# A change to a kernel

A Trainium2 kernel in raw Bass. Each change is traced through the code before it is run; then its result is given, and at the end why.

## The inputs

From the reference program:

~~~python
D_MODEL = 2048
BATCH = 1
SEQ = 256
DEPTH = 1
MEM_LEN = 256
EPS = 1e-6
SG_CHUNK = 128
SG_GROUPS = 8
SG_WIDTH = D_MODEL // 2
SG_GROUP_DIM = SG_WIDTH // SG_GROUPS
GLA_HEADS = 4
GLA_DK = D_MODEL // 2
GLA_DV = D_MODEL
GLA_HEAD_K = GLA_DK // GLA_HEADS
GLA_HEAD_V = GLA_DV // GLA_HEADS
GLA_GATE_RANK = 16
GLA_TAU = 16.0
GLA_CHUNK = 64
GLA_LOG_DECAY_MIN = -1.0
XA_HEADS = 4
XA_HEAD_DIM = 128
XA_WIDTH = XA_HEADS * XA_HEAD_DIM
D_FF = 5632
CONV_WIDTH = 3
IN_SPLITS = (2 * SG_WIDTH, GLA_DK, GLA_DK, GLA_DV, GLA_DV, GLA_GATE_RANK, D_MODEL, D_MODEL)
N_IN = 2 * SG_WIDTH + 2 * GLA_DK + 2 * GLA_DV + GLA_GATE_RANK + 2 * D_MODEL
CHUNK = 64
D_MIX = D_MODEL
ATTN_WIDTH = D_MIX // 2
SSD_WIDTH = D_MIX - ATTN_WIDTH
ATTN_HEAD_DIM = 128
ATTN_Q_HEADS = ATTN_WIDTH // ATTN_HEAD_DIM
ATTN_KV_HEADS = 2
ROPE_THETA = 500000.0
ROPE_PARTIAL_DIV = 4
IDX_HEADS = 16
IDX_HEAD_DIM = 64
IDX_TOPK_MAX = 256
Q_BLOCK = 128
SSD_HEAD_DIM = 64
SSD_HEADS = SSD_WIDTH // SSD_HEAD_DIM
def setup_inputs(seed=0):
    out = dict(first_inputs(seed))
    for name, value in second_inputs(seed + 1).items():
        if name != "x":
            out[name + "_2"] = value
    return out
def setup_inputs(seed=0):
    import zlib
    import numpy as np
    out = dict(_drawn_inputs(seed))
    spreads = {}
    factors = {'conv_b_2': 8.0, 'd_skip_2': 8.0, 'ssd_norm_w_2': 3.147, 'ln_b_2': 5.571, 'sg_ln_b': 2.875}
    for name, (base, spread) in spreads.items():
        noise = np.random.default_rng([zlib.crc32(name.encode()), seed]).standard_normal(out[name].shape)
        drawn = base * np.exp(spread * noise) if base else spread * noise
        out[name] = __import__('jax').numpy.asarray(drawn.astype(out[name].dtype))
    for name, factor in factors.items():
        out[name] = (out[name] * factor).astype(out[name].dtype)
    return out
~~~

## The kernel

This version passes the check below. Parts that the changes do not touch are left out, as marked.

~~~python
import math
import numpy as np
import concourse.bass as bass
from concourse import mybir
F = mybir.dt.float32
R = mybir.dt.float32r
ALU = mybir.AluOpType
ACT = mybir.ActivationFunctionType
AX = mybir.AxisListType
SEQ = 256
D = 2048
KC = D // 128
FF = 5632
EPS = 1e-6
LN_EPS = 1e-5
# ... lines 16 to 32 left out
        half = rot // 2
        inv = np.float32(500000.0) ** (-np.arange(half, dtype=np.float32) * np.float32(2.0) / np.float32(rot))
# ... lines 35 to 39 left out
def build(nc, I, cst_d, out_d):
    engines = ("pe", "dve", "act", "pool", "sp")
    queue = {e: [] for e in engines}
    sem = {e: nc.alloc_semaphore("s_" + e) for e in engines}
# ... lines 44 to 51 left out
    def put(e, fn, waits, signal=True):
        todo = []
        for s, n in tokens(waits):
            if seen[e].get(s.num, 0) < n:
                seen[e][s.num] = n
                todo.append((s, n))
        if signal:
            count[e] += 1
        queue[e].append((todo, fn, signal))
        return (sem[e], count[e]) if signal else None
    def tt(out, a, b, op, *w):
        return put("dve", lambda e: e.tensor_tensor(out, a, b, op), w)
    def ts(out, a, s1, op0, s2, op1, *w):
        if op1 is None:
            return put("dve", lambda e: e.tensor_scalar(out, a, s1, None, op0), w)
        return put("dve", lambda e: e.tensor_scalar(out, a, s1, s2, op0, op1), w)
    def stt(out, a, s, b, op0, op1, *w):
        return put("dve", lambda e: e.scalar_tensor_tensor(out=out, in0=a, scalar=s, in1=b, op0=op0, op1=op1), w)
# ... lines 70 to 73 left out
    def recip(out, a, *w):
        return put("dve", lambda e: e.reciprocal(out, a), w)
    def reduce(out, a, op, *w):
        return put("dve", lambda e: e.tensor_reduce(out, a, AX.X, op), w)
    def act(out, a, func, *w, bias=0.0, scale=1.0, accum=None):
        if accum is None:
            return put("act", lambda e: e.activation(out, a, func, bias=bias, scale=scale), w)
        return put("act", lambda e: e.activation(out, a, func, bias=bias, scale=scale, accum_out=accum), w)
    last_junk = {}
    def square(junk, a, accum, *w):
        t = act(junk, a, ACT.Square, w, last_junk.get(junk.name), accum=accum)
        last_junk[junk.name] = t
        return t
    def mm(out, l, r, start, stop, *w, sig=False, share=False):
        return put("pe", lambda e: e.matmul(out, l, r, start=start, stop=stop, skip_group_check=share), w, sig)
    def tr(out, a, *w, sig=False):
        return put("pe", lambda e: e.transpose(out, a, ident), w, sig)
    def load(e, out, src, *w):
        nsem[0] += 1
        s = nc.alloc_semaphore(f"s_ld{nsem[0]}")
        put(e, lambda g: g.dma_start(out, src).then_inc(s, 16), w, False)
# ... lines 95 to 101 left out
    RAW, SPL, XT, A, B, C, G, DD, M, K0 = 0, 24, 72, 104, 120, 128, 148, 164, 180, 196
# ... lines 103 to 105 left out
    xth = at(XT, [128, KC, 256], R)
    xtl = at(XT + 16, [128, KC, 256], R)
    cst = at(K0, [128, C_END])
    ident = cst[:, C_ID:C_ID + 128]
# ... lines 110 to 114 left out
    VT = at(K0 + 4, [128, 6 * 128])
# ... lines 116 to 118 left out
    dg = at(K0 + 9.25, [128, 256])
# ... lines 120 to 130 left out
    def small(n):
        used[0] += n
        assert used[0] <= 256
        return st[:, used[0] - n:used[0]]
    ps = [[nc.alloc_psum_tensor(f"ps{s}{b}", [128, 512], F)[:, :] for b in range(2)] for s in range(2)]
    ms = [nc.alloc_psum_tensor(f"pm{b}", [128, 512], F)[:, :] for b in range(4)]
    mfree = [[], [], [], []]
    mnext = [0]
    def bank():
        b = mnext[0] % 4
        mnext[0] += 1
        return b, ms[b], mfree[b]
    def v3(ap, n):
# ... lines 144 to 153 stand in the diff
        hooks.setdefault((name, unit), []).append(fn)
    def run():
        units = []
        for gi, g in enumerate(groups):
            k = 0
            ui = 0
            while k < g["kcs"]:
                nk = min(g["chunk"], g["kcs"] - k)
                units.append((gi, ui, k, nk))
                k += nk
                ui += 1
        n_units = len(units)
        raw_sem = [nc.alloc_semaphore(f"s_raw{i}") for i in range(3)]
        raw_cnt = [0, 0, 0]
        landed, hi, lo, done = {}, {}, {}, {}
        set_free = [[], []]
        def dma(n):
            gi, ui, k, nk = units[n]
# ... lines 172 to 177 left out
            k0 = g["k_off"] + k
            for c0, c in g["cols"]:
                src = g["w"][k0 * 128:(k0 + nk) * 128, c0:c0 + c].rearrange("(k p) c -> p k c", p=128)
                d = dst[:, :, o:o + c]
                put("sp", lambda e, d=d, src=src, s=s: e.dma_start(d, src).then_inc(raw_sem[s], 16), w, False)
# ... lines 183 to 185 left out
        def split_hi(n):
            gi, ui, k, nk = units[n]
            s = n % 3
            m = nk * sum(c for _, c in groups[gi]["cols"])
            hi[n] = act(wh[s][:, 0:m], raw[s][:, 0:m], ACT.Copy, landed[n], done.get(n - 3))
        def split_lo(n):
            gi, ui, k, nk = units[n]
            s = n % 3
            m = nk * sum(c for _, c in groups[gi]["cols"])
            lo[n] = tt(wl[s][:, 0:m], raw[s][:, 0:m], wh[s][:, 0:m].bitcast(F), ALU.subtract,
                       landed[n], hi[n], done.get(n - 3))
        def products(n):
            gi, ui, k, nk = units[n]
            g = groups[gi]
            s = n % 3
            pset = ps[gi % 2]
            nc_ = sum(c for _, c in g["cols"])
            h3 = wh[s][:, 0:nk * nc_].rearrange("p (k c) -> p k c", c=nc_)
            l3 = wl[s][:, 0:nk * nc_].rearrange("p (k c) -> p k c", c=nc_)
            w = [hi[n], lo[n]]
            if ui == 0:
                w += [set_free[gi % 2]]
            last_unit = k + nk == g["kcs"]
            toks = []
# ... lines 210 to 215 stand in the diff
                    if g["kind"] == "tok":
                        xs_ = slice(b * 128, b * 128 + 128)
                        trio = [(g["xh"][:, kg, xs_], h3[:, kk, :]), (g["xh"][:, kg, xs_], l3[:, kk, :]),
                                (g["xl"][:, kg, xs_], h3[:, kk, :])]
                        for q, (l, r) in enumerate(trio):
                            tok = mm(pset[b][:, 0:nc_], l, r, kg == 0 and q == 0, kg == g["kcs"] - 1 and q == 2, w,
                                     sig=final and q == 2)
                            w = []
                    else:
                        for f in range(2):
                            cs = slice((2 * b + f) * 128, (2 * b + f + 1) * 128)
# ... lines 227 to 229 left out
                            for q, (l, r) in enumerate(trio):
                                tok = mm(o, l, r, kg == 0 and q == 0 and f == 0, kg == g["kcs"] - 1 and q == 2, w,
                                         sig=final and f == 1 and q == 2, share=True)
# ... lines 233 to 237 left out
            if last_unit:
                r = g["evac"](pset, toks)
                set_free[gi % 2] = r
        for n in range(min(3, n_units)):
            dma(n)
        for n in range(min(2, n_units)):
            split_hi(n)
            split_lo(n)
            if n + 3 < n_units:
# ... lines 247 to 265 stand in the diff
        a, b = small(k), small(k)
        t = ts(a, ssq, 1.0 / n, ALU.mult, eps, ALU.add, *w)
        t = act(b, a, ACT.Sqrt, t)
        c = small(k)
        t = recip(c, b, t)
        return c, t
    def to_features(src, gcol, dst_h, dst_l, ready, kcs, src_ok, dst_ok, k0=0, scaled=None, early=False):
        turned = {}
        def turn_chunks(k2, tbs):
            if k2 not in turned:
                turned[k2] = [bank(), None]
            bi, b, fr = turned[k2][0]
            for j in range(2):
                for tb in tbs:
                    o = b[:, j * 256 + tb * 128:j * 256 + tb * 128 + 128]
                    i_ = src[:, tb, (k2 + j) * 128:(k2 + j + 1) * 128]
                    sig = j == 1 and tb == 1
                    if scaled is None:
                        t = tr(o, i_, fr, src_ok(k2 + j, tb), sig=sig)
                    else:
                        t = mm(o, i_, dg[:, 128 * tb:128 * tb + 128], True, True, fr, src_ok(k2 + j, tb), scaled[tb],
                               sig=sig)
# ... lines 288 to 295 left out
        for k2 in range(k0, kcs, 2):
# ... lines 297 to 299 left out
            if gcol is None:
                th = act(dst_h[:, k2:k2 + 2, :], v3(b, 256), ACT.Copy, last, dst_ok)
# ... lines 302 to 313 left out
    def half_sums(x, tb, hf, junk, ssq, ok, junk_ok):
        j = 2 * tb + hf
        c = slice(1024 * hf, 1024 * hf + 1024)
        return square(junk[:, c], x[:, tb, c], ssq[:, j:j + 1], ok, junk_ok)
    def prenorm_diag(ssq, tb, t):
        s1 = small(1)
        t1 = tt(s1, ssq[:, 2 * tb:2 * tb + 1], ssq[:, 2 * tb + 1:2 * tb + 2], ALU.add, t)
        r, t1 = rstd_of(s1, D, EPS, t1)
        return ts(dg[:, 128 * tb:128 * tb + 128], ident, r, ALU.mult, None, None, t1, T.get("dgpe"), t_id)
    def prenorm_sums(x, junk, ok, junk_ok):
        ssq = small(4)
# ... lines 325 to 329 left out
    def turn(x, gcol, key, ok, dst_ok, scaled, dst_h=None, dst_l=None, k0=0, k1=KC, early=False):
# ... lines 331 to 333 left out
    def tok_store(y, i, y_ok, part=None, tag=None, g=None, g_ok=None, add=False, junk=None, junk_ok=None,
                  tail=None):
        c = slice(i * 512, (i + 1) * 512)
        def evac(p, done):
            free, ready = [], []
            for tb in range(2):
                o = y[:, tb, c]
                if part is None:
                    t = T["dn0"] = vcopy(o, p[tb], done[tb], y_ok())
                    free.append(t)
                    ready.append(t)
                    continue
                acc = part[:, tb * 4 + i:tb * 4 + i + 1]
                if add:
# ... lines 348 to 360 stand in the diff
                    tail(tb, [t, t2])
                ready += [t, t2]
            T.setdefault(tag, []).extend(ready)
            return free
        return evac
    def postnorm(y, part, x, tag, x_ok):
        ssq = small(2)
        t = reduce(ssq, v3(part, 4), ALU.add, T[tag])
        r, t = rstd_of(ssq, D, EPS, t)
# ... lines 370 to 385 stand in the diff
            return b, act(b, a, ACT.Sqrt, t)
        def inverse(b, t):
            c = small(1)
            return c, recip(c, b, t)
        def diag_root(tb):
            s = small(1)
            return root(s, tt(s, ssq[:, 2 * tb:2 * tb + 1], ssq[:, 2 * tb + 1:2 * tb + 2], ALU.add, sq[tb, 0], sq[tb, 1]))
# ... lines 393 to 424 stand in the diff
    vraw = at(B, [128, 6 * 128])
    t_id = load("act", ident, cst_d[:, 0:128])
    t_pn = load("act", vraw[0:16, 0:128], I["pre_norm_mix"][0].rearrange("(r p) -> r p", p=128))
    act(small(1), ident[:, 0:1], ACT.Sqrt, t_id)
    t_ones = vset(ones, 1.0)
    x_ap = at(DD, [128, 2, D])
    x_src = I["x"][0].rearrange("(b p) d -> p b d", p=128)
    t_x = [[load("sp", x_ap[:, tb, 1024 * hf:1024 * hf + 1024], x_src[:, tb, 1024 * hf:1024 * hf + 1024])
            for hf in range(2)] for tb in range(2)]
# ... lines 434 to 454 left out
    t_dsk = load("pool", dsk, on_all(I["d_skip_2"][0]))
    junk0 = at(M, [128, D])
    def first_vectors():
        bi, b, fr = bank()
        tl = put("pe", lambda e, b=b: e.transpose(b[:, 0:16], vraw[0:16, 0:128], ident[0:16, 0:16]), [t_pn, t_id])
# ... lines 460 to 465 stand in the diff
        bi, b, fr = bank()
        tl = put("pe", lambda e, b=b: e.transpose(b[:, 0:100], vraw[0:100, 0:128], ident[0:100, 0:100]), [fr, tv[0], t_pn])
        T["vt"] = vcopy(VT[:, 16:100], b[:, 16:100], tl)
        mfree[bi] = [T["vt"]]
        bi, b, fr = bank()
        for i in range(4):
            tl = put("pe", lambda e, b=b, i=i: e.transpose(b[:, 128 * i:128 * i + 88],
                                                           vraw[0:88, 128 * (i + 1):128 * (i + 2)], ident[0:88, 0:88]),
                     [fr, tv[i + 1]])
        t = vcopy(v3(VT[:, 128:640], 128)[:, :, 0:88], v3(b, 128)[:, :, 0:88], tl)
        mfree[bi] = [t]
        bi, b, fr = bank()
        tl = put("pe", lambda e, b=b: e.transpose(b[:, 0:64], vraw[0:64, 640:768], ident[0:64, 0:64]),
                 [fr, tv[5], t_cst])
        T["vt2"] = vcopy(VT[:, 640:704], b[:, 0:64], tl)
        mfree[bi] = [T["vt2"]]
# ... lines 482 to 501 left out
        def f(p, done):
            r = [act(vs[:, tb, i * 512:(i + 1) * 512], p[tb], ACT.Gelu, done[tb]) for tb in range(2)]
            T["vs%d" % i] = r
            return r
        return f
    def evac_u(i):
        def f(p, done):
            r = [act(uT[:, 4 * i + 2 * b_:4 * i + 2 * b_ + 2, :], v3(p[b_], 256), ACT.Gelu, done[b_]) for b_ in range(2)]
            T["u%d" % i] = r
            return r
# ... lines 512 to 573 left out
        def f(p, done):
            r = [act(dst[:, 4 * i + 2 * b_:4 * i + 2 * b_ + 2, :], v3(p[b_], 256), ACT.Sigmoid, done[b_], ok())
                 for b_ in range(2)]
            T[tag + str(i)] = r
            return r
# ... lines 579 to 583 left out
        def f(p, done):
            r = []
            for b_ in range(2):
                o = sig_a[:, 4 * i + 2 * b_:4 * i + 2 * b_ + 2, :]
                r.append(tt(o, v3(p[b_], 256), o, ALU.mult, done[b_], T["sa%d" % i]))
            T["ma_%d" % i] = r
            return r
# ... lines 591 to 613 left out
        bi, b, fr = bank()
        for tb in range(2):
            tl = tr(b[0:16, tb * 128:(tb + 1) * 128], glr[:, 16 * tb:16 * tb + 16], fr, T["glr"], sig=(tb == 1))
        T["glrT"] = vcopy(glrT, b[0:16, 0:256], tl)
        mfree[bi] = [T["glrT"]]
# ... lines 619 to 674 left out
        def f(p, done):
            r = [vcopy(qT[:, 4 * i + 2 * b_:4 * i + 2 * b_ + 2, :], v3(p[b_], 256), done[b_], T["pe:pa3"])
                 for b_ in range(2)]
            T["q%d" % i] = r
            return r
        return f
    def evac_k(i):
        def f(p, done):
            r = [vcopy(kT[:, 4 * i + 2 * b_:4 * i + 2 * b_ + 2, :], v3(p[b_], 256), done[b_]) for b_ in range(2)]
            T["k%d" % i] = r
            return r
# ... lines 686 to 695 left out
        def f():
            T.setdefault("ks", []).extend(
                tt(E[:, :, EO[i]:EO[i] + 64 * (i + 1)], E[:, :, EO[i]:EO[i] + 64 * (i + 1)],
                   kT[:, :, 0:64 * (i + 1)], ALU.mult, T["E"], T["k0"], T["k1"]) for i in part)
            if 3 in part:
                z = AT.rearrange("p h (a b) -> p (h a) b", b=256)[64:128, :, 0:64]
                T["ATz"] = vset(z, 0.0, T["ks"])
# ... lines 703 to 730 left out
        def f(p, done):
            r = [vcopy(v_t[:, tb, 512 * i:512 * i + 512], p[tb], done[tb], T["yaT"][6]) for tb in range(2)]
            T["v%d" % i] = r
            return r
# ... lines 735 to 765 left out
        def f(p, done):
            r = [act(og[:, tb, 512 * i:512 * i + 512], p[tb], ACT.Silu, done[tb], T["b"], T["E"], T["eb"], T["y"]) for tb in range(2)]
            T["og%d" % i] = r
            return r
# ... lines 770 to 776 left out
        def f():
            for cb in range(2):
                j = cb * 4 + h
                o = o_t[:, cb, 512 * h:512 * h + 512]
                T["yb%d%d" % (cb, h)] = stt(o, o, T["or"][:, j:j + 1], og[:, cb, 512 * h:512 * h + 512], ALU.mult,
                                            ALU.mult, T["orok"], T["og%d" % h])
# ... lines 783 to 788 left out
        def f():
            to_features(o_t, lambda k: VT[:, 24 + k % 4:25 + k % 4], ybTh, ybTl, T.setdefault("ybT", {}), k0 + 4,
                        lambda k, tb: T["yb%d%d" % (tb, k // 4)],
                        [T["yb%d3" % cb] for cb in range(2)] + [T["go3"]], k0)
# ... lines 793 to 818 left out
    xx = at(C, [128, 2, D])
    memTh = at(M, [128, KC, 256], R)
    memTl = at(DD, [128, KC, 256], R)
    junkB = at(B, [128, D])
    junk_wo = at(B + 4, [128, 512])
    junk_xo = at(A + 4, [128, 512])
    junk_dn = at(C + 16, [128, 512])
    def mem_load():
        s = I["mem"][0].rearrange("(b p) d -> p b d", p=128)
        ok = [T["pe:pb0"], T["ybT"][15]]
# ... lines 829 to 838 left out
        def f():
            turn(xx, gcols(44), "memT", T["mem"], [T["mt0"], T["mt1"]], T["memh"], memTh, memTl, k0, k0 + 4)
            if k0 == 12:
                s = I["x"][0].rearrange("(b p) d -> p b d", p=128)
                T["x"] = [load("pool", xx[:, tb, :], s[:, tb, :], T["memT"][15]) for tb in range(2)]
# ... lines 844 to 857 left out
    pxT = at(B, [128, 8, 256])
# ... lines 859 to 884 left out
    XS = 128.0 ** -0.5
# ... lines 886 to 919 left out
    def xa_out():
        for h2 in range(0, 4, 2):
            bi, b, fr = bank()
            for j in range(2):
                for mc in range(2):
                    tl = mm(b[:, 256 * j:256 * j + 256], vx[:, mc, (h2 + j) * 128:(h2 + j + 1) * 128],
                            pxT[:, 2 * (h2 + j) + mc, :], mc == 0, mc == 1, fr, T["pxT"], T["vx"],
                            sig=(j == 1 and mc == 1))
                    fr = []
            th = act(oxh[:, h2:h2 + 2, :], v3(b, 256), ACT.Copy, tl)
            tl_ = tt(oxl[:, h2:h2 + 2, :], v3(b, 256), oxh[:, h2:h2 + 2, :].bitcast(F), ALU.subtract, th)
            mfree[bi] = [tl_]
            T["oxT"][h2] = T["oxT"][h2 + 1] = [th, tl_]
    hook("xo0", 0, xa_out)
    yM = at(M, [128, 2, D])
    part2 = small(8)
# ... lines 936 to 942 stand in the diff
    HF = FF // 256
    ach = at(G, [128, HF, 256], R)
    acl = at(G + 22, [128, HF, 256], R)
    cvt = [at(B + 4 * s, [128, 1024]) for s in range(2)]
    cv = [[cvt[s][:, 256 * j:256 * j + 256] for j in range(4)] for s in range(2)]
    gate_up = [[cvt[s][:, 512 * j:512 * j + 512] for j in range(2)] for s in range(2)]
    def norm2():
        turn(xx, gcols(60), "h3", T["x2"], T["pe:xq"], T["x2h"], k1=8, early=True)
    def norm2b():
        turn(xx, gcols(60), "h3", T["x2"], T["pe:xq"], T["x2h"], k0=8)
    yA2 = at(A, [128, 2, D])
    T["acT"] = {}
    ngr = [0]
    def evac_up(half, i):
        def f(p, done):
# ... lines 958 to 960 left out
            cols = [half * HF + 2 * i, half * HF + 2 * i + 1, 44 + half * HF + 2 * i, 44 + half * HF + 2 * i + 1]
            ok = [T.get("cv%d" % s), T["h3"][15], T["vt2"]]
            r = []
            for b_ in range(2):
                for j in range(2):
                    q = 2 * b_ + j
                    t = act(c[q], p[b_][:, 256 * j:256 * j + 256], ACT.Identity, done[b_], ok,
                            bias=VT[:, 128 + cols[q]:129 + cols[q]], scale=VT[:, 512 + cols[q]:513 + cols[q]])
                for j in range(2):
                    q = 2 * b_ + j
                    t1 = stt(c[q][:, 1:256], p[b_][:, 256 * j:256 * j + 255], VT[:, 384 + cols[q]:385 + cols[q]],
# ... lines 972 to 979 left out
            k = slice(2 * i, 2 * i + 2)
            wok = [T["pe:xo3"], T["x2"]] if half == 0 else [T["pe:dn03"]]
            th = act(ach[:, k, :], v3(cu, 256), ACT.Copy, t, wok)
            tl_ = tt(acl[:, k, :], v3(cu, 256), ach[:, k, :].bitcast(F), ALU.subtract, th, wok)
            T["cv%d" % s] = tl_
            T["acT"][(half, 2 * i)] = T["acT"][(half, 2 * i + 1)] = [th, tl_]
# ... lines 986 to 991 stand in the diff
            c0 = half * HF * 128 + 256 * i
            group("up%d_%d" % (half, i), I["ffn_w_up"][0], KC, [(c0, 256), (FF + c0, 256)], "feat", xth, xtl,
                  reader("h3"), evac_up(half, i))
# ... lines 995 to 1003 stand in the diff
        act(small(1), ones[:, 0:1], ACT.Sqrt, t_ones)
    hook("xo1", 0, load_sqrt)
    hook("dn13", 1, load_sqrt)
    hook("w22", 1, load_sqrt)
    def gb3_load():
        T["yA2"] = T["dn0"]
# ... lines 1010 to 1020 stand in the diff
    kv = at(B, [128, 2, 512])
    kaT = at(B + 4, [128, 2, 256])
    score = at(B + 6, [128, 2, 256])
    amask = at(C + 16, [128, 2, 256])
    rt = [at(C + 18 + 0.5 * i, [128, 128]) for i in range(4)]
# ... lines 1026 to 1030 left out
    def rope(x3_, half, tb, col_c, col_s, n, ok):
# ... lines 1032 to 1036 left out
        t1 = tt(r_[1], b, sn, ALU.mult)
# ... lines 1038 to 1042 left out
    def evac_small(p, done):
        r = []
        T["dtr"] = [tt(dt_[:, 16 * tb:16 * tb + 16], p[tb][:, 112:128], dtb, ALU.add, done[tb], t_dtb) for tb in range(2)]
        for tb in range(2):
            t0 = vcopy(ki2[:, tb, 0:64], p[tb][:, 0:64], done[tb])
            t1 = ts(widx[:, 16 * tb:16 * tb + 16], p[tb][:, 64:80], 1.0 / 32.0, ALU.mult, None, None)
# ... lines 1049 to 1053 left out
    def softplus():
# ... lines 1055 to 1070 left out
        T["adt"] = ts(adt, adt, -1.0, ALU.mult, None, None, t)
    hook("qi1", 0, softplus)
    def evac_qi(i):
        def f(p, done):
            r = []
            for tb in range(2):
                o = qi[:, tb, 512 * i:512 * i + 512]
                t = vcopy(o, p[tb], done[tb], T["h4"][15])
                r.append(t)
                T["qi%d%d" % (i, tb)] = rope(v3(o, 64), 8, tb, C_CI, C_SI, 8, t)
# ... lines 1081 to 1088 stand in the diff
        bi, b, fr = bank()
        for tb in range(2):
            tl = tr(b[:, tb * 128:tb * 128 + 128], ki2[:, tb, :], fr, T["ki0"], T["ki1"], sig=(tb == 1))
            fr = []
        T["kiT"] = vcopy(kiT, b[:, 0:256], tl)
        mfree[bi] = [T["kiT"]]
# ... lines 1095 to 1110 left out
    def index_scores(qb, q4):
        def f():
            nk = 128 * (qb + 1)
            bs = [bank(), bank()]
# ... lines 1115 to 1167 left out
        for tb in range(2):
# ... lines 1169 to 1173 left out
    def turn_k():
        bi, b, fr = bank()
        for g in range(2):
            for tb in range(2):
                tl = tr(b[:, 256 * g + 128 * tb:256 * g + 128 * tb + 128], kv[:, tb, 128 * g:128 * g + 128], fr,
                        T["kv0"], T["kv1"], sig=(g == 1 and tb == 1))
                fr = []
        T["kaT"] = vcopy(kaT, v3(b, 256), tl)
        mfree[bi] = [T["kaT"]]
    hook("xb0", 1, turn_k)
# ... lines 1184 to 1206 stand in the diff
    xdt = at(DD + 8, [128, 2, 1024])
    cbm = at(M, [128, 4, 384])
    sr = at(M + 8, [128, 4, 384])
    Wm = at(G + 8, [128, 4, 384])
    zs = at(G, [128, 2, 1024])
    def turn_xs(i):
        def f():
            for c2 in range(4 * i, 4 * i + 4, 2):
                bi, b, fr = bank()
# ... lines 1216 to 1228 left out
        def f():
            d3 = bc(dt_[:, 16 * tb:16 * tb + 16].unsqueeze(2), [128, 16, 64])
            T["xdt%d" % tb] = tt(v3(xdt[:, tb, :], 64), v3(xs[:, tb, :], 64), d3, ALU.mult,
                                 [T["xs%d" % j] for j in range(4)], T["dt"])
            k3 = bc(dsk.unsqueeze(2), [128, 16, 64])
            T["ys%d" % tb] = tt(v3(xs[:, tb, :], 64), v3(xs[:, tb, :], 64), k3, ALU.mult, T["xdt%d" % tb], t_dsk)
# ... lines 1235 to 1253 left out
        def f():
            r = []
            for j in range(4):
                h = 4 * g + j
                a0, a1 = adt[:, h:h + 1], adt[:, 16 + h:16 + h + 1]
                ok = [T["adt"], T["cbpe"], T.get("srpe")]
                r.append(ts(sr[:, j, 0:128], triu, a0, ALU.mult, None, None, ok))
                r.append(ts(sr[:, j, 128:256], ones, a0, ALU.mult, None, None, t_ones))
                r.append(ts(sr[:, j, 256:384], triu, a1, ALU.mult, None, None))
            T["sr"] = r
# ... lines 1264 to 1286 left out
        def f():
            T["W"] = tt(Wm, Wm, bc(cbm[:, g:g + 1, :], [128, 4, 384]), ALU.mult, T["dec"], T["cb%d" % g])
# ... lines 1289 to 1305 left out
    for n_, u_, fn in [
            ("q21", 0, ssd_steps(0)), ("q21", 1, ssd_decays(0)),
            ("q21", 2, ssd_weigh(0)), ("q21", 2, ssd_steps(1)), ("q21", 3, ssd_y(0)), ("q21", 3, ssd_decays(1)),
            ("zs0", 0, ssd_weigh(1)), ("zs0", 0, ssd_steps(2)), ("zs0", 1, ssd_y(1)), ("zs0", 1, ssd_decays(2)),
            ("zs0", 2, ssd_weigh(2)), ("zs0", 2, ssd_steps(3)), ("zs0", 3, ssd_y(2)), ("zs0", 3, ssd_decays(3)),
            ("zs1", 0, ssd_weigh(3)), ("zs1", 1, ssd_y(3))]:
# ... lines 1312 to 1318 left out
        def f(p, done):
            r = []
            for tb in range(2):
                o = qa[:, tb, 512 * i:512 * i + 512]
                t = vcopy(o, p[tb], done[tb])
                r.append(t)
                T["qa%d%d" % (i, tb)] = rope(v3(o, 128), 16, tb, C_CA, C_SA, 4, t)
            return r
# ... lines 1327 to 1400 left out
    for (n_, u_), fn in zip([("zs1", 1), ("zs1", 3), ("za0", 0), ("za0", 1), ("za0", 3), ("za1", 0)],
                            [at_scores(0), at_turn(0), at_out(0), at_scores(1), at_turn(1), at_out(1)]):
        hook(n_, u_, fn)
    def evac_zs(i):
        def f(p, done):
            r = []
            for tb in range(2):
                o = zs[:, tb, 512 * i:512 * i + 512]
                r.append(act(o, p[tb], ACT.Silu, done[tb], T["sc1"], T["w1"], T["adt"]))
            T["zs%d" % i] = r
            return r
# ... lines 1412 to 1416 left out
    def ssd_gate(i):
        def f():
            for tb in range(2):
                y_ = xs[:, tb, 512 * i:512 * i + 512]
                t = tt(y_, y_, zs[:, tb, 512 * i:512 * i + 512], ALU.mult, T["zs%d" % i], [T["y%d" % g] for g in range(4)])
                for g in (2 * i, 2 * i + 1):
                    T["gs%d%d" % (tb, g)] = square(junk_g, xs[:, tb, 256 * g:256 * g + 256],
                                                   gssq[:, 4 * tb + g:4 * tb + g + 1], t, T["wpe"])
# ... lines 1425 to 1429 left out
        for tb in range(2):
# ... lines 1431 to 1435 left out
    def evac_za(i):
        def f(p, done):
            r = []
            for b_ in range(2):
                c = slice(4 * i + 2 * b_, 4 * i + 2 * b_ + 2)
                t = act(zt[b_] if i else zk[b_], p[b_], ACT.Silu, done[b_], T["gs13"] if i else T["wpe"], T["W"])
                r.append(t)
                T["za%d%d" % (i, b_)] = t
            return r
        return f
# ... lines 1446 to 1453 stand in the diff
                c = slice(c0, c0 + 2)
                z3 = v3(z, 256)
                t = tt(z3, z3, oaT[:, c, :], ALU.mult, T["za%d%d" % (i, b_)], T["oa00"], T["oa01"], T["oa10"], T["oa11"])
# ... lines 1457 to 1468 stand in the diff
    bst = at(B, [128, 2, 24])
# ... lines 1470 to 1476 stand in the diff
            for tb in range(2):
                o = y5[:, tb, 512 * i:512 * i + 512]
                t = stt(o, xx[:, tb, 512 * i:512 * i + 512], ALPHA, p[tb], ALU.mult, ALU.add, done[tb], T["x3"], T["opv"],
                        T["paT"])
                r.append(t)
                so = bst[:, tb, 6 * i:6 * i + 6]
                T["bs%d%d" % (tb, i)] = put("dve", lambda e, so=so, o=o: e.bn_stats(so, o), [t])
            return r
        return f
    for i in range(4):
        group("w2%d" % i, I["w_out_2"][0], KC, [(512 * i, 512)], "tok", xth, xtl, reader("mix"), evac_w2(i))
    run()
    o_dst = out_d[0].rearrange("(b p) d -> p b d", p=128)
    s_out = nc.alloc_semaphore("s_out")
    n_out = 0
    for tb in range(2):
        mv = small(2)
        s3 = bst[:, tb, :]
        t = put("dve", lambda e, mv=mv, s3=s3: e.bn_aggr(mv, s3), [T["bs%d%d" % (tb, i)] for i in range(4)])
        r, t = rstd_of(mv[:, 1:2], 1.0, LN_EPS, t)
        for hf in range(2):
            c = slice(1024 * hf, 1024 * hf + 1024)
            y_ = y5[:, tb, c]
            t1 = ts(y_, y_, mv[:, 0:1], ALU.subtract, r, ALU.mult, t)
            t1 = tt(y_, y_, lg[:, c], ALU.mult, t1, T["lg"])
            t1 = tt(y_, y_, lb[:, c], ALU.add, t1, T["lb"])
            d_ = o_dst[:, tb, c]
            put("sp", lambda e, d_=d_, y_=y_: e.dma_start(d_, y_).then_inc(s_out, 16), [t1], False)
            n_out += 16
    put("sp", None, [(s_out, n_out)], False)
    def play(name, e):
        for todo, fn, signal in queue[name]:
            for s, n in todo:
                e.wait_ge(s, n)
            if fn is None:
                continue
            ins = fn(e)
            if signal:
                ins.then_inc(sem[name], 1)
    with nc.Block() as block:
        @block.sync
        def _(e):
            play("sp", e)
# ... lines 1520 to 1532 left out
def kernel(**inputs):
# ... lines 1534 to 1543 left out
    cst = nc.dram_tensor("in_shape_constants", c.shape, F, kind="ExternalInput").ap()
# ... lines 1545 to 1548 left out
~~~

## The check

Each version is built for the chip and then run in the instruction-level simulator with its race detector on. The run must end, and the outputs must be finite and agree with the reference within bounds. A version can fail by a data race, a semaphore race, a deadlock, NaN or inf, wrong values, a read of memory that it has not written, or a refusal by the build. The simulator fills memory that was never written with NaN and refuses most reads of bytes that still belong to an earlier tile.

## Change 1, to the kernel above

~~~diff
--- before.py
+++ after.py
@@ -144,10 +144,14 @@
         return ap.rearrange("p (a b) -> p a b", b=n)
     def bc(ap, shape):
         return ap.to_broadcast(shape)
+    def keep_warm(n, *w):
+        bi, b, fr = bank()
+        for i in range(n):
+            mm(b[:, 0:128], ident, ident, True, True, fr, w)
     groups = []
-    def group(name, w, kcs, cols, kind, xh, xl, ready, evac, chunk=4, k_off=0):
+    def group(name, w, kcs, cols, kind, xh, xl, ready, evac, chunk=4, k_off=0, late=0):
         groups.append(dict(name=name, w=w, kcs=kcs, cols=cols, kind=kind, xh=xh, xl=xl, ready=ready,
-                           evac=evac, chunk=chunk, k_off=k_off))
+                           evac=evac, chunk=chunk, k_off=k_off, late=late))
     T = {}
     hooks = {}
     def hook(name, unit, fn):
@@ -210,6 +214,9 @@
             order = [(b, kk) for b in range(2) for kk in range(nk)] if last_unit else \
                 [(b, kk) for kk in range(nk) for b in range(2)]
             for b, kk in order:
+                    if kk == nk // 2 and b == 0:
+                        for fn in hooks.pop((g["name"], ui + 0.5), []):
+                            fn()
                     kg = k + kk
                     w = w + [g["ready"](kg)]
                     final = kk == nk - 1 and (b == 1 or last_unit)
@@ -247,19 +254,35 @@
                 dma(n + 3)
             for fn in hooks.pop(("first", n), []):
                 fn()
+        owed = None
         for n in range(n_units):
             gi, ui, k, nk = units[n]
             for fn in hooks.pop((groups[gi]["name"], "first" if ui == 0 else None), []):
                 fn()
-            if n + 2 < n_units:
+            if owed is not None:
+                if owed not in hi:
+                    split_hi(owed)
+                split_lo(owed)
+                if owed + 3 < n_units:
+                    dma(owed + 3)
+                owed = None
+            late = k + nk == groups[gi]["kcs"] and groups[gi]["late"]
+            if n + 2 < n_units and not late:
                 split_hi(n + 2)
             for fn in hooks.pop((groups[gi]["name"], ui), []):
                 fn()
-            if n + 2 < n_units:
+            if late:
+                products(n)
+                if late < 3:
+                    split_hi(n + 2)
+            if late >= 2:
+                owed = n + 2
+            elif n + 2 < n_units:
                 split_lo(n + 2)
                 if n + 5 < n_units:
                     dma(n + 5)
-            products(n)
+            if not late:
+                products(n)
         assert not hooks, hooks.keys()
     def rstd_of(ssq, n, eps, *w):
         k = ssq.shape[-1]
@@ -348,13 +371,9 @@
                     t = tt(o, p[tb], o, ALU.add, done[tb], y_ok())
                     free.append(t)
                     t = square(junk, o, acc, t, junk_ok())
-                    if tail is not None:
-                        tail(tb, None, mid=True)
                     t2 = tt(o, o, g[:, c], ALU.mult, t, g_ok())
                 else:
                     t = square(junk, p[tb], acc, done[tb], junk_ok())
-                    if tail is not None:
-                        tail(tb, None, mid=True)
                     t2 = tt(o, p[tb], g[:, c], ALU.mult, t, g_ok(), y_ok())
                     free.append(t2)
                 if tail is not None:
@@ -370,16 +389,21 @@
         return [[stt(x[:, tb, 1024 * hf:1024 * hf + 1024], y[:, tb, 1024 * hf:1024 * hf + 1024], r[:, tb:tb + 1],
                      x[:, tb, 1024 * hf:1024 * hf + 1024], ALU.mult, ALU.add, t, x_ok) for hf in range(2)]
                 for tb in range(2)]
-    def entrance(y, part, x, tag, sums):
+    def entrance(y, part, x, tag):
         ok = T[tag] = [[None, None], [None, None]]
         ssq = small(4)
         sq, rs = {}, {}
         def half(tb, hf):
             c = slice(1024 * hf, 1024 * hf + 1024)
+            if (tb, hf) == (0, 1):
+                w = rs[tb][1]
+                o, y_, r = x[:, tb, c], y[:, tb, c], rs[tb][0]
+                ok[tb][hf] = put("pool", lambda e: e.scalar_tensor_tensor(out=o, in0=y_, scalar=r, in1=o, op0=ALU.mult,
+                                                                          op1=ALU.add), [w])
+                return
             ok[tb][hf] = stt(x[:, tb, c], y[:, tb, c], rs[tb][0], x[:, tb, c], ALU.mult, ALU.add, rs[tb][1])
         def square_half(tb, hf):
-            if sums:
-                sq[tb, hf] = half_sums(x, tb, hf, junkB, ssq, ok[tb][hf], T["pe:xv"])
+            sq[tb, hf] = half_sums(x, tb, hf, junkB, ssq, ok[tb][hf], T["pe:xv"])
         def root(s, *w):
             a, b = small(1), small(1)
             t = ts(a, s, 1.0 / D, ALU.mult, EPS, ALU.add, *w)
@@ -393,32 +417,28 @@
         def diag(tb, r):
             c, t = inverse(*r)
             T[tag + "h"][tb] = ts(dg[:, 128 * tb:128 * tb + 128], ident, c, ALU.mult, None, None, t, T["dgpe"])
-        def tail(tb, w, mid=False):
-            if mid:
-                if tb == 1:
-                    half(0, 1)
-                return
+        def tail(tb, w):
             s = small(1)
             r = root(s, reduce(s, part[:, 4 * tb:4 * tb + 4], ALU.add, w))
             if tb == 0:
                 rs[0] = inverse(*r)
                 half(0, 0)
+                half(0, 1)
                 return
             square_half(0, 0)
-            if ok[0][1] is None:
-                half(0, 1)
             rs[1] = inverse(*r)
             half(1, 0)
             square_half(0, 1)
-            if sums:
-                T[tag + "h"] = [None, None]
-                r0 = diag_root(0)
+            half(1, 1)
+            T[tag + "h"] = [None, None]
+            r0 = diag_root(0)
             square_half(1, 0)
-            half(1, 1)
             square_half(1, 1)
-            if sums:
-                diag(0, r0)
-                diag(1, diag_root(1))
+            keep_warm(10)
+            keep_warm(5, ok[1][0])
+            keep_warm(6, ok[1][1])
+            diag(0, r0)
+            diag(1, diag_root(1))
         return tail
     def on_all(vec):
         return vec.partition_broadcast(128)
@@ -460,6 +480,7 @@
         T["vt0"] = vcopy(VT[:, 0:16], b[:, 0:16], tl)
         mfree[bi] = [T["vt0"]]
     first_vectors()
+    keep_warm(4)
     ssq0, t0 = prenorm_sums(x_ap, junk0, t_x, None)
     th0 = prenorm_scale(ssq0, t0)
     def turn_vectors():
@@ -936,7 +957,7 @@
     for i in range(4):
         group("xo%d" % i, I["xa_wo"][0], 4, [(512 * i, 512)], "tok", oxh, oxl, reader("oxT"),
               tok_store(yM, i, lambda: T["pe:xv"], part2, "sq2", gb, lambda: T["gb2"], junk=junk_xo,
-                        junk_ok=lambda: T["pxT"], tail=entrance(yM, part2, xx, "x2", True) if i == 3 else None))
+                        junk_ok=lambda: T["pxT"], tail=entrance(yM, part2, xx, "x2") if i == 3 else None), late=3 * (i == 3))
     def gb2_load():
         T["gb2"] = load("pool", gb, on_all(I["post_norm_xa"][0]), T["x1"])
     hook("xq", 0, gb2_load)
@@ -986,6 +1007,27 @@
             return r
         return f
     part3 = small(8)
+    def evac_last(p, done):
+        c = slice(1536, 2048)
+        add, sq, root = [], [], []
+        for tb in range(2):
+            o = yA2[:, tb, c]
+            add.append(tt(o, p[tb], o, ALU.add, done[tb]))
+            sq.append(square(junk_dn, o, part3[:, 4 * tb + 3:4 * tb + 4], add[tb], T["pe:xo3"]))
+        T["sq3"] += sq
+        T["r3"], T["x3d"], inv = [], [], []
+        for tb in range(2):
+            s, a, b = small(1), small(1), small(1)
+            t = reduce(s, part3[:, 4 * tb:4 * tb + 4], ALU.add, sq[tb])
+            t = ts(a, s, 1.0 / D, ALU.mult, EPS, ALU.add, t)
+            inv.append((b, act(b, a, ACT.Sqrt, t)))
+        for tb in range(2):
+            r = small(1)
+            t = recip(r, *inv[tb])
+            T["r3"].append((r, t))
+            T["x3d"].append(ts(dg[:, 128 * tb:128 * tb + 128], ident, r, ALU.mult, None, None, t, T["dgpe"]))
+        T["y3"] = [tt(yA2[:, tb, c], yA2[:, tb, c], gb3[:, c], ALU.mult, sq[tb], T["gb3"]) for tb in range(2)]
+        return add
     gb3 = at(B, [128, D])
     for half in range(2):
         for i in range(HF // 2):
@@ -995,9 +1037,10 @@
         for i in range(4):
             group("dn%d%d" % (half, i), I["ffn_w_down"][0], HF, [(512 * i, 512)], "tok", ach, acl,
                   (lambda half: lambda k: T["acT"][(half, k)])(half),
+                  evac_last if half and i == 3 else
                   tok_store(yA2, i, lambda: T["yA2"], part3, "sq3", gb3, lambda: T["gb3"], True, junk_dn,
-                            lambda: T["pe:xo3"], entrance(yA2, part3, xx, "x3", False) if i == 3 else None) if half else tok_store(yA2, i, lambda: T["h3"][15]),
-                  k_off=half * HF)
+                            lambda: T["pe:xo3"]) if half else tok_store(yA2, i, lambda: T["h3"][15]),
+                  k_off=half * HF, late=2 if half == 1 and i == 3 else 0)
     hook("up0_0", "first", norm2)
     hook("up0_0", 1, norm2b)
     def load_sqrt():
@@ -1010,11 +1053,45 @@
         T["gb3"] = load("pool", gb3, on_all(I["post_norm_ffn"][0]), T["cv0"], T["cv1"])
     hook("dn10", 1, gb3_load)
     w2 = I["w_in_2"][0]
-    def norm3(k0):
-        def f():
-            to_features(xx, None, xth, xtl, T.setdefault("h4", {}), k0 + 8, lambda k, tb: T["x3"][tb][k // 8],
-                        T["pe:up1_10"], k0, early=k0 == 0)
-        return f
+    x3b = {}
+    def x2_turn(tb):
+        def f():
+            for k2 in range(0, 8, 2):
+                if tb == 0:
+                    x3b[k2] = bank()
+                bi, b, fr = x3b[k2]
+                for j in range(2):
+                    T["x2pe"] = mm(b[:, j * 256 + tb * 128:j * 256 + tb * 128 + 128],
+                                   xx[:, tb, (k2 + j) * 128:(k2 + j + 1) * 128], ident, tb == 0 and j == 0, False,
+                                   fr, T["x2"], sig=(tb == 1 and j == 1 and k2 == 6), share=True)
+        return f
+    def norm3a():
+        x2_turn(1)()
+        T["h4"] = {}
+        last = {}
+        for tb in range(2):
+            for k2 in range(0, 8, 2):
+                b = x3b[k2][1]
+                for j in range(2):
+                    last[k2] = mm(b[:, j * 256 + tb * 128:j * 256 + tb * 128 + 128],
+                                  yA2[:, tb, (k2 + j) * 128:(k2 + j + 1) * 128], dg[:, 128 * tb:128 * tb + 128],
+                                  False, True, T["x3d"][tb], T["sq3"], sig=(tb == 1 and j == 1), share=True)
+        for k2 in range(0, 8, 2):
+            bi, b, fr = x3b[k2]
+            th = act(xth[:, k2:k2 + 2, :], v3(b, 256), ACT.Copy, last[k2], T["pe:up1_10"])
+            tl = tt(xtl[:, k2:k2 + 2, :], v3(b, 256), xth[:, k2:k2 + 2, :].bitcast(F), ALU.subtract, th)
+            T["h4"][k2] = T["h4"][k2 + 1] = [th, tl]
+            mfree[bi] = [tl]
+        T["x3p"] = last[6]
+    def x3_half(hf):
+        c = slice(1024 * hf, 1024 * hf + 1024)
+        return [stt(xx[:, tb, c], yA2[:, tb, c], T["r3"][tb][0], xx[:, tb, c], ALU.mult, ALU.add, T["r3"][tb][1],
+                    T["y3"], T["x2pe"]) for tb in range(2)]
+    def norm3b():
+        T["x3h"] = x3_half(1)
+        T["x3"] = [x3_half(0), T["x3h"]]
+    def norm3c():
+        to_features(xx, None, xth, xtl, T["h4"], KC, lambda k, tb: T["x3h"][tb], T["pe:up1_10"], 8)
     h4 = reader("h4")
     qi = at(A, [128, 2, 1024])
     qiT = at(A + 8, [128, 8, 256])
@@ -1081,8 +1158,10 @@
             return r
         return f
     group("qi0", w2, KC, [(2560, 512)], "tok", xth, xtl, h4, evac_qi(0))
-    hook("qi0", "first", norm3(0))
-    hook("qi0", 1, norm3(8))
+    hook("dn13", 5, x2_turn(0))
+    hook("qi0", "first", norm3a)
+    hook("qi0", 0, norm3b)
+    hook("qi0", 1.5, norm3c)
     group("kiw", w2, KC, [(3584, 80), (6704, 48)], "tok", xth, xtl, h4, evac_small, chunk=16)
     group("qi1", w2, KC, [(3072, 512)], "tok", xth, xtl, h4, evac_qi(1))
     def turn_ki():
@@ -1184,23 +1263,34 @@
     xb = at(M, [128, 16, 256])
     def evac_xb(i):
         def f(p, done):
-            r = []
+            r, taps = [], []
             for b_ in range(2):
                 for j in range(2):
                     c = 4 * i + 2 * b_ + j
                     t = act(xb[:, c, :], p[b_][:, 256 * j:256 * j + 256], ACT.Identity, done[b_], T["pe:dn13"],
                             bias=VT[:, 84 + c:85 + c], scale=VT[:, 640 + 48 + c:640 + 49 + c])
-                for j in range(2):
-                    c = 4 * i + 2 * b_ + j
-                    for tap in range(1, 4):
+                taps.append(t)
+            for b_ in range(2):
+                ts_ = [taps[b_], taps[b_]]
+                for tap in range(1, 4):
+                    for j in range(2):
+                        c = 4 * i + 2 * b_ + j
                         wc = VT[:, 640 + 16 * (3 - tap) + c:640 + 16 * (3 - tap) + c + 1]
-                        t = stt(xb[:, c, tap:256], p[b_][:, 256 * j:256 * j + 256 - tap], wc, xb[:, c, tap:256],
-                                ALU.mult, ALU.add, t)
-                r.append(t)
+                        ts_[j] = stt(xb[:, c, tap:256], p[b_][:, 256 * j:256 * j + 256 - tap], wc, xb[:, c, tap:256],
+                                     ALU.mult, ALU.add, ts_[j])
+                r.append(ts_)
+            T["xbc%d" % i] = r
+            return r
+        return f
+    def silu_xb(i):
+        def f():
+            for b_ in range(2):
                 c = 4 * i + 2 * b_
-                T["xb%d" % c] = T["xb%d" % (c + 1)] = act(xb[:, c:c + 2, :], xb[:, c:c + 2, :], ACT.Silu, t)
-            return r
-        return f
+                T["xb%d" % c] = T["xb%d" % (c + 1)] = act(xb[:, c:c + 2, :], xb[:, c:c + 2, :], ACT.Silu,
+                                                          T["xbc%d" % i][b_])
+        return f
+    for i in range(4):
+        hook("xb%d" % (i + 1) if i < 3 else "q20", 0, silu_xb(i))
     for i in range(4):
         group("xb%d" % i, w2, KC, [(4688 + 512 * i, 512)], "feat", xth, xtl, h4, evac_xb(i))
     xs = at(DD, [128, 2, 1024])
@@ -1446,8 +1536,8 @@
     zk = [at(G + 12 + 2 * i, [128, 512]) for i in range(2)]
     for i in range(2):
         group("za%d" % i, w2, KC, [(1536 + 512 * i, 512)], "feat", xth, xtl, h4, evac_za(i))
-    def mix_attn():
-        for i in range(2):
+    def mix_attn(i):
+        def f():
             for b_ in range(2):
                 z = (zt if i else zk)[b_]
                 c0 = 4 * i + 2 * b_
@@ -1457,12 +1547,19 @@
                 th = act(xth[:, c, :], z3, ACT.Copy, t, T["pe:za1"])
                 tl_ = tt(xtl[:, c, :], z3, xth[:, c, :].bitcast(F), ALU.subtract, th, T["pe:za1"])
                 T["mix"][c0] = T["mix"][c0 + 1] = [th, tl_]
-        rr = {}
-        to_features(xs, lambda k: VT[:, 76 + k:77 + k], xth[:, 8:16, :], xtl[:, 8:16, :], rr, 8,
-                    lambda k, tb: T["yn%d" % tb], T["pe:za1"])
-        for k in range(8):
-            T["mix"][8 + k] = rr[k]
-    hook("w20", 0, mix_attn)
+        return f
+    def mix_ssd(k0):
+        def f():
+            rr = {}
+            to_features(xs, lambda k: VT[:, 76 + k:77 + k], xth[:, 8:16, :], xtl[:, 8:16, :], rr, k0 + 4,
+                        lambda k, tb: T["yn%d" % tb], T["pe:za1"], k0)
+            for k in rr:
+                T["mix"][8 + k] = rr[k]
+        return f
+    hook("za1", 3, mix_attn(0))
+    hook("w20", 0, mix_attn(1))
+    hook("w20", 0.5, mix_ssd(0))
+    hook("w20", 1.5, mix_ssd(4))
     y5 = at(M, [128, 2, D])
     lg = at(DD, [128, D])
     lb = at(DD + 8, [128, D])
@@ -1470,7 +1567,7 @@
     def ln_loads():
         T["lg"] = load("pool", lg, on_all(I["ln_g_2"][0]), T["mix"][15])
         T["lb"] = load("pool", lb, on_all(I["ln_b_2"][0]), T["mix"][15])
-    hook("w20", 1, ln_loads)
+    hook("w20", 2, ln_loads)
     def evac_w2(i):
         def f(p, done):
             r = []
~~~

### Trace

**Step 1. Inventory, in diff order.**
- `keep_warm`: unsignalled matmuls into a rotating `ms` bank. `group` gains `late`.
- `products`: hooks at `ui + 0.5`, fired at `kk == nk // 2 and b == 0`.
- `run`: `owed` and `late` reorder splits, DMA and products.
- `tok_store`: mid tails removed.
- `entrance`: `sums` dropped, half (0,1) moved to the pool engine, `keep_warm` calls added.
- `keep_warm(4)` after `first_vectors`.
- `xo3` gets late=3 and `dn13` late=2 with `evac_last` (writes `yA2`, `part3`, `dg`).
- `x2_turn`, `norm3a/b/c`: all four `ms` banks, `xth/xtl`, `xx`.
- `evac_xb` split, with Silu moved to a hook.
- `mix_attn(i)` and `mix_ssd(k0)` split over `za1` 3 and `w20` 0, 0.5, 1.5. `ln_loads` moves to `w20` 2.

**Step 2. keep_warm.** Can it overwrite a bank still being read? Each matmul waits on `fr`, the bank's last readers. `mfree` is not updated, but the next writer of the bank is also PE, and the Trainium skill (TensorE page) says matmuls start and complete in program order. `ident` was already waited for through `t_id` in `first_vectors`. The output is never read. In `tail`, no accumulation is open in an `ms` bank. Closed.

**Step 3. The run loop at xo3.** kcs 4, chunk 4: one unit n, `late = 3`. `split_hi(n+2)` is skipped, products run, `owed = n+2`. At n+1, the "first" hook `norm2` runs, then `split_hi(owed)`, `split_lo(owed)`, `dma(n+5)`. `products(n+1)` needs `hi[n+1]`, `lo[n+1]`, which trip n-1 made. `products(n+2)` comes a trip after the owed splits. The raw slot is (n+5)%3 = (n+2)%3, so the DMA is still emitted after its readers. For groups other than xo3 and dn13 `late` is False or 0, and `False >= 2` is false.

**Step 4. The run loop at dn13.** HF = 22 gives units 4,4,4,4,4,2, so ui 0..5. `hook("dn13", 5, ...)` exists and fires. late=2: products, then `split_hi(n+2)`, then owed; `owed not in hi` is false next trip, so only lo and DMA are emitted. Deadlock? Every token names an instruction already put, so emission order is a topological order across queues. No cycle.

**Step 5. Pool half in entrance.** It waits only on `rs[0][1]`, the reciprocal's DVE token. Does that cover `yM[:, 0, 1024:]`? Its last write is `t2` of group 3, tb 0, put on DVE before the reciprocal, and the reciprocal's chain waits on `[t, t2]` through `reduce`. Both operands are SBUF float32, legal for a GpSimd access; no PSUM operand. Its token enters `ok[0][1]`, so `square_half(0,1)`, `norm2` and `wok` (`T["x2"]`) wait for it. `acl` at G+22 = 170..192 overlaps `yM` at 180, and `wok` carries `T["x2"]`. The skill does not say whether GpSimd takes this particular instruction; nothing printed shows a refusal.

**Step 6. entrance order.** `half(1,1)` precedes `square_half(1,1)`, and `ok[1][0]` and `ok[1][1]` exist before the keep_warm calls. `T["x2h"]` is created before `diag(0, r0)`. The mid branches carried no waits of their own. Fine.

**Step 7. evac_last.** Adds wait on `done[tb]`; squares wait on the add; the reduce waits on `sq[tb]`, an ACT token later than the squares of groups 0..2. `T["y3"]` multiplies after `sq[tb]`. `small` use is 8 against 12 before, so the 256 limit is not strained. `dg` is written after `T["dgpe"]`.

**Step 8. PSUM bits in x2_turn and norm3a.** Per bank, columns are j*256 + tb*128. Order: tb0 j0 with start (clears the bank's bits), tb0 j1 start False (bit clear, overwrites), then tb1 j0 and j1 likewise. `norm3a` then adds `yA2` times `dg` with start False: all four ranges have set bits, so x2 + r*y results. The skill's PSUM page gives exactly this rule. Is any bank taken in between? `evac_last` calls no `bank()`, and `norm3a` is the next user. `xx` and `yA2` chunks 0..7 are columns 0..1023; those of `yA2` are finished by groups 0 and 1 and covered by `T["sq3"]`, and the reads of `xx` wait on `T["x2"]`.

**Step 9. x3 halves.** They overwrite `xx` after `T["x2pe"]`. That name ends at tb=1, k2=6, j=1, the signalled call, so it is not None. `norm3b` is at qi0 0; `norm3c` at 1.5 puts chunks 8..15 before unit 2 reads them. `evac_qi` overwrites A after `T["h4"][15]`, whose DVE token is later than `x3_half(0)`. `T["x3"]` is now made at qi0 0; printed users come later. Hidden ones cannot be judged.

**Step 10. evac_xb.** `taps[b_]` is the second ACT read of bank `p[b_]`; DVE starts on that bank only after it, so ACT on `p[1]` and DVE on `p[0]` use different banks. Each tap waits on `ts_[j]`. Silu waits on both chains. Its hooks are at unit 0 of the next group, registered before the `turn_xs` definitions.

**Step 11. mix_attn(0) at za1 unit 3.** Is `T["pe:za1"]` there before za1's last unit? The assignment is in left-out lines 233 to 237, which stand before the printed `if last_unit:`; `done[n]` needs a token per unit, and `final` signals in every unit. That placement points to one per unit, here unit 2's token. Units 0..2 read kg 0..11; the write covers chunks 0..3, while unit 3 reads 12..15. No overlap. Inputs: `za0` was evacuated, `at_out(1)` is at za1 0.

**Step 12. The rest of the mix.** `mix_attn(1)` writes 4..7 before w20 unit 0. `mix_ssd(0)` fills 8..11 in unit 0 and `mix_ssd(4)` fills 12..15 in unit 1; units 2 and 3 read them. `ln_loads` at 2 finds `T["mix"][15]`, and that token follows the PE reads of `xs` at DD. The half hook fires once per unit, with b == 0, in both orders, so `assert not hooks` holds.

**Step 13. Weighing.** No fault was reached. The riskiest new access is `mix_attn(0)` writing `xth` chunks 0..3 while za1 runs; the wait on `T["pe:za1"]` at unit 2 closes it. The remaining doubt is in that hidden assignment, hidden users of `T["x3"]`, and the pool instruction. The forecast is that the version should pass.

Verdict before the run: it passes the check (chance of passing: 82 in 100).

### Result

The version was refused by the build.

~~~text
ValueError: I-3273: Engine Pool is invalid for TensorScalarPtr instruction. Must be DVE. A scalar_tensor_tensor runs only on the Vector engine (DVE), and the compiler refuses the program. Use nc.vector.scalar_tensor_tensor
  line 1620, in build: @block.gpsimd
  line 1622, in _: play("pool", e)
  line 1610, in play: ins = fn(e)
  line 401, in <lambda>: ok[tb][hf] = put("pool", lambda e: e.scalar_tensor_tensor(out=o, in0=y_, scalar=r, in1=o, op0=ALU.mult,
~~~

## Trying a fix

The build refuses a TensorScalarPtr instruction on engine Pool with I-3273: `scalar_tensor_tensor` runs only on the Vector engine. Line 401 is the put in `entrance`; lines 1610, 1622 and 1620 merely play the pool queue. During xo3's `evac`, `tail(0, ...)` calls `half(0, 1)`, and the changed branch `(tb, hf) == (0, 1)` queues that call on "pool". Step 5 of the trace checked its waits and memory, and left the legality open. A repair must form `y * r + x` in instructions that Pool accepts. Returning the half to `stt` would also do, but would give up the move. Two `tensor_tensor` calls keep it there: multiply `yM` by the broadcast `r`, then add to `xx`, the second waiting on the first. No other printed line puts compute on "pool".

~~~diff
--- before.py
+++ after.py
@@ -399,6 +399,6 @@
                 w = rs[tb][1]
                 o, y_, r = x[:, tb, c], y[:, tb, c], rs[tb][0]
-                ok[tb][hf] = put("pool", lambda e: e.scalar_tensor_tensor(out=o, in0=y_, scalar=r, in1=o, op0=ALU.mult,
-                                                                          op1=ALU.add), [w])
+                t = put("pool", lambda e: e.tensor_tensor(y_, y_, bc(r, [128, 1024]), ALU.mult), [w])
+                ok[tb][hf] = put("pool", lambda e: e.tensor_tensor(o, o, y_, ALU.add), [t])
                 return
             ok[tb][hf] = stt(x[:, tb, c], y[:, tb, c], rs[tb][0], x[:, tb, c], ALU.mult, ALU.add, rs[tb][1])
~~~

Both Pool instructions are plain `tensor_tensor` on float32 SBUF, so the refused form is gone. The multiply overwrites `yM[:, 0, 1024:]`, which no later printed step reads; `acl` overlaps it but waits on `T["x2"]`, which holds the add's token. The wait on `w` covers the earlier DVE writes. New risks are the zero-step broadcast on Pool and a fault that the refusal hid. The kernel was fully emitted before the refusal, so missing names are excluded. Chance of passing: 84 in 100.

The patched version passed the check.

The run confirms that Pool accepts both `tensor_tensor` calls, the broadcast of `r` included; the patched version was not run on a chip. The patch cures the fault and keeps the half on Pool, giving up the single fused instruction and the old contents of `yM[:, 0, 1024:]`. The forecast's "missing names are excluded" is too strong: `put` only stores `fn`, so lambdas not yet played were untested. No other printed place needs mending.

## Why change 1 failed

The rule comes from the build's message: the engine that runs an instruction must accept its opcode, and a `scalar_tensor_tensor` belongs to the Vector engine. Waits, bytes and operands play no part. Before the change `half(0, 1)` went through `stt`, whose `put("dve", ...)` fixes the engine, so these lines could not meet the refusal.

On a chip. The build refuses this version, so no program exists and nothing reaches a chip.

The trace in hindsight. Step 5 went wrong. It examined the right line, raised the question whether GpSimd takes this instruction, and then continued: "nothing printed shows a refusal". It tested memory, dtype and waits only, so it let readable operands stand for a legal opcode. Step 13 repeated the doubt and still ranked `mix_attn(0)` as the riskiest access.

The printed code gave a warning. Every other printed use of this instruction goes through `stt`, which is fixed to `put("dve", ...)`, and this diff hunk is the first printed place that hands it to `"pool"`. That is a lack of support, not a proof, but it left the opcode unestablished. The patched version shows that the waits step 5 examined were sufficient for the check once the opcodes were legal and the add waited for the multiply.

Step 6 is also loose: the removed mid branch called `half(0, 1)`, whose `stt` waits on `rs[0][1]`. The wait is not lost, because the moved call keeps it. The recount of `small` in step 7, 8 against 12, is correct.

To carry over. When a change moves an instruction to another engine, establish that the engine accepts that opcode, since correct operands and waits do not show it; in particular, `scalar_tensor_tensor` belongs to the Vector engine and the build refuses it on Pool.
